# A change to a kernel

A Trainium2 kernel in Tile. Each change is traced through the code before it is run; then its result is given, and at the end why.

## The inputs

From the reference program:

~~~python
D_MODEL = 1024
BATCH = 1
SEQ = 1024
DEPTH = 2
N_A = max(1, DEPTH // 2)
N_B = DEPTH - N_A
D_RNN = 1280
RNN_BLOCKS = 10
RNN_BW = D_RNN // RNN_BLOCKS
CONV_WIDTH = 4
LRU_C = 8.0
N_HEADS = 8
QK_NOPE = 128
QK_ROPE = 64
V_DIM = 128
KV_RANK = 256
Q_RANK = 384
ROPE_THETA = 10000.0
Q_BLOCK = 128
ATTN_SCALE = (QK_NOPE + QK_ROPE) ** -0.5
EPS = 1e-6
kernel_name = "yoco_rglru_mla_hybrid"
_drawn_inputs = setup_inputs
def setup_inputs(seed: int = 0) -> dict:
    key = jax.random.key(seed)
    ks = jax.random.split(key, 24)
    f32 = jnp.float32
    nrm = lambda k, shape, fan_in: jax.random.normal(k, shape, f32) * (fan_in ** -0.5)
    gain = lambda k, shape: 1.0 + 0.02 * jax.random.normal(k, shape, f32)
    small = lambda k, shape: 0.01 * jax.random.normal(k, shape, f32)
    u = jax.random.uniform(ks[8], (N_A, D_RNN), f32, 0.9, 0.999)
    a0 = u ** (1.0 / LRU_C)
    lam = jnp.log(a0) - jnp.log1p(-a0)
    return {
        "x": jax.random.normal(ks[0], (BATCH, SEQ, D_MODEL), f32),
        "norm_a": gain(ks[1], (N_A, D_MODEL)),
        "w_in_a": nrm(ks[2], (N_A, D_MODEL, 2 * D_RNN), D_MODEL),
        "conv_w": nrm(ks[3], (N_A, CONV_WIDTH, D_RNN), CONV_WIDTH),
        "conv_b": small(ks[4], (N_A, D_RNN)),
        "w_rg": nrm(ks[5], (N_A, RNN_BLOCKS, RNN_BW, RNN_BW), RNN_BW),
        "b_rg": small(ks[6], (N_A, D_RNN)),
        "w_ig": nrm(ks[7], (N_A, RNN_BLOCKS, RNN_BW, RNN_BW), RNN_BW),
        "b_ig": small(ks[9], (N_A, D_RNN)),
        "lru_lambda": lam,
        "w_out_a": nrm(ks[10], (N_A, D_RNN, D_MODEL), D_RNN),
        "norm_kv": gain(ks[11], (D_MODEL,)),
        "w_dkv": nrm(ks[12], (D_MODEL, KV_RANK + QK_ROPE), D_MODEL),
        "kv_norm": gain(ks[13], (KV_RANK,)),
        "w_uk": nrm(ks[14], (KV_RANK, N_HEADS, QK_NOPE), KV_RANK),
        "w_uv": nrm(ks[15], (KV_RANK, N_HEADS, V_DIM), KV_RANK),
        "norm_b": gain(ks[16], (N_B, D_MODEL)),
        "w_in_b": nrm(ks[17], (N_B, D_MODEL, Q_RANK + N_HEADS * V_DIM), D_MODEL),
        "q_norm": gain(ks[18], (N_B, Q_RANK)),
        "w_uq": nrm(ks[19], (N_B, Q_RANK, N_HEADS, QK_NOPE + QK_ROPE), Q_RANK),
        "w_out_b": nrm(ks[20], (N_B, N_HEADS * V_DIM, D_MODEL), N_HEADS * V_DIM),
        "final_norm": gain(ks[21], (D_MODEL,)),
    }
def setup_inputs(seed=0):
    import zlib
    import numpy as np
    out = dict(_drawn_inputs(seed))
    spreads = {}
    factors = {'norm_a': 5.453,
     'b_rg': 8.0,
     'b_ig': 8.0,
     'norm_kv': 8.0,
     'kv_norm': 8.0,
     'norm_b': 8.0,
     'q_norm': 8.0,
     'final_norm': 2.748}
    for name, (base, spread) in spreads.items():
        noise = np.random.default_rng([zlib.crc32(name.encode()), seed]).standard_normal(out[name].shape)
        drawn = base * np.exp(spread * noise) if base else spread * noise
        out[name] = __import__('jax').numpy.asarray(drawn.astype(out[name].dtype))
    for name, factor in factors.items():
        out[name] = (out[name] * factor).astype(out[name].dtype)
    return out
~~~

## The kernel

This version passes the check below.

~~~python
from contextlib import ExitStack
import numpy as np
import concourse.bass as bass
import concourse.tile as tile
from concourse import mybir
from concourse.masks import make_identity
F32 = mybir.dt.float32
F32R = mybir.dt.float32r
AF = mybir.ActivationFunctionType
ALU = mybir.AluOpType
AX = mybir.AxisListType
PSUM = bass.MemoryType.PSUM
DRAM = bass.MemoryType.DRAM
S = 1024
D = 1024
NKT = 8
NCT = 10
NH = 8
EPS = 1e-6
SCALE = 192 ** -0.5
NEG = -1e30
P = 128
NPAGES = 36
NSPILL = 4
WPRI = 50
GSIG = 0
PEORD = 0
TLS = 0
DEPQ = "gpsimd"
LOOK = 2
FILL = (1, 1, 1, 1, 1, 1, 1, 1)
PVD = 2
TF = 2
HW = 512
NA, CW, CB, BR, BI, LAM, NKV, KVN, NB, QN, FN, NVEC = 0, 8, 48, 58, 68, 78, 88, 96, 98, 106, 109, 117
def trunk(tc, xT, wina, vecs, wgate, wouta, winc, wuk, wuv, wuq, wuqr, woutb, rope, outT, dbg=None):
    nc = tc.nc
    V, A, T, G = nc.vector, nc.scalar, nc.tensor, nc.gpsimd
    dbg = dbg or {}
    DQ = getattr(nc, DEPQ)
    es = ExitStack()
    if PEORD:
        es.enter_context(tc.manual_schedule(engines={mybir.EngineType.PE}))
    con = es.enter_context(tc.tile_pool(name="con", bufs=1))
    pgs = es.enter_context(tc.tile_pool(name="pgs", bufs=NPAGES))
    wp = es.enter_context(tc.tile_pool(name="wp", bufs=4))
    dp = es.enter_context(tc.tile_pool(name="dp", bufs=1, space=DRAM))
    uid = [0]
    def nm(s):
        uid[0] += 1
        return f"{s}_{uid[0]}"
    def page(dt=F32R):
        return pgs.tile([P, S], dt, tag="pg", name=nm("pg"))
    def f(ap):
        return ap.bitcast(F32)
    def hl(src, hi, lo):
        A.activation(out=hi, in_=src, func=AF.Copy)
        V.tensor_tensor(out=lo, in0=src, in1=f(hi), op=ALU.subtract)
    def wload(src, n, gain=None, tag="w", pool=wp, rb=2, hb=4, pri=True, cast=False):
        with tc.high_priority(offset=WPRI if pri else 0):
            raw = pool.tile([P, n], F32, tag=tag + "r", bufs=rb, name=nm("wr"))
            hi = pool.tile([P, n], F32R, tag=tag + "h", bufs=hb, name=nm("wh"))
            lo = pool.tile([P, n], F32R, tag=tag + "l", bufs=hb, name=nm("wl"))
            nc.sync.dma_start(out=raw, in_=src)
            if gain is not None:
                k = n // P
                r3 = raw.rearrange("p (k m) -> p k m", m=P)
                V.tensor_tensor(out=r3, in0=r3, in1=gain.unsqueeze(2).to_broadcast([P, k, P]), op=ALU.mult)
            if cast:
                G.dma_start(out=hi, in_=src)
                V.tensor_tensor(out=lo, in0=raw, in1=f(hi), op=ALU.subtract)
            else:
                hl(raw, hi, lo)
        return hi, lo
    def wtile(src, nk, gain=None, step=4, cast=False):
        ks = []
        for k0 in range(0, nk, step):
            k1 = min(nk, k0 + step)
            hi, lo = wload(src[:, k0 * P:k1 * P], (k1 - k0) * P, None if gain is None else gain[:, k0:k1], cast=cast)
            for k in range(k1 - k0):
                ks.append((hi[:, k * P:(k + 1) * P], lo[:, k * P:(k + 1) * P]))
        return ks
    def mm3(ps, w, r, first, last):
        T.matmul(out=ps, lhsT=w[0], rhs=r[0], start=first, stop=False)
        T.matmul(out=ps, lhsT=w[0], rhs=r[1], start=False, stop=False)
        T.matmul(out=ps, lhsT=w[1], rhs=r[0], start=False, stop=last)
    def mmt(ps, ws, rs, sl, first=True, last=True):
        n = len(ws)
        for k in range(n):
            mm3(ps, ws[k], (rs[k][0][:, sl], rs[k][1][:, sl]), first and k == 0, last and k == n - 1)
    def hs(h):
        return slice(h * HW, (h + 1) * HW)
    vec = con.tile([P, NVEC], F32, name="vec")
    nc.sync.dma_start(out=vec, in_=vecs)
    tiny = con.tile([P, 1], F32, name="tiny")
    V.memset(tiny, 1e-30)
    onesd = con.tile([P, P], F32, name="onesd")
    V.memset(onesd, 1.0)
    def rstd(acc_half, out, ps, inv, y, u):
        T.matmul(out=ps, lhsT=onesd, rhs=acc_half, start=True, stop=True)
        A.activation(out=y, in_=ps, func=AF.Abs_reciprocal_sqrt, scale=inv)
        V.tensor_tensor(out=u, in0=y, in1=y, op=ALU.mult)
        V.scalar_tensor_tensor(out=u, in0=ps, scalar=inv, in1=u, op0=ALU.mult, op1=ALU.mult)
        V.scalar_tensor_tensor(out=out, in0=u, scalar=-3.0, in1=y, op0=ALU.add, op1=ALU.mult)
    def sumsq(acc, sq, first, n):
        if first:
            V.scalar_tensor_tensor(out=acc, in0=acc, scalar=EPS * n / P, in1=sq, op0=ALU.add, op1=ALU.add)
        else:
            V.tensor_tensor(out=acc, in0=acc, in1=sq, op=ALU.add)
    def byr(out, src, r):
        V.scalar_tensor_tensor(out=out, in0=src, scalar=-0.5, in1=r, op0=ALU.mult, op1=ALU.mult)
    ident = con.tile([P, P], F32, name="ident")
    make_identity(nc, ident)
    mask = con.tile([P, P], F32, name="mask")
    G.memset(mask, 0.0)
    G.affine_select(out=mask, in_=mask, compare_op=ALU.is_ge, fill=NEG, base=0, pattern=[[-1, P]], channel_multiplier=1)
    pr_ = ExitStack()
    rbp = pr_.enter_context(tc.tile_pool(name="rbp", bufs=1))
    pa = ExitStack()
    ta = pa.enter_context(tc.tile_pool(name="ta", bufs=2))
    pp = ExitStack()
    psp = pp.enter_context(tc.tile_pool(name="psp", bufs=8, space=PSUM))
    def tt(dt=F32):
        return ta.tile([P, HW], dt, tag="t", bufs=14, name=nm("t"))
    def pst():
        return psp.tile([P, HW], F32, tag="ps", name=nm("ps"))
    spc = con.tile([P, 2, NCT], F32, name="spc")
    lam = vec[:, LAM:LAM + NCT]
    def softplus():
        tl_ = [con.tile([P, NCT], F32, name=f"sp{i}") for i in range(5)]
        ti = con.tile([P, NCT], mybir.dt.int32, name="spi")
        y, n, fr, p_, q = tl_
        V.tensor_scalar(out=y, in0=lam, scalar1=-1.0, scalar2=None, op0=ALU.mult)
        V.tensor_tensor(out=y, in0=y, in1=lam, op=ALU.min)
        V.tensor_scalar(out=y, in0=y, scalar1=-87.0, scalar2=None, op0=ALU.max)
        V.tensor_scalar(out=n, in0=y, scalar1=1.4426950408889634, scalar2=None, op0=ALU.mult)
        V.tensor_copy(out=ti, in_=n)
        V.tensor_copy(out=n, in_=ti)
        V.scalar_tensor_tensor(out=fr, in0=n, scalar=-0.693359375, in1=y, op0=ALU.mult, op1=ALU.add)
        V.scalar_tensor_tensor(out=fr, in0=n, scalar=2.12194440e-4, in1=fr, op0=ALU.mult, op1=ALU.add)
        c = 1.0
        cs = []
        for k in range(1, 13):
            c /= k
            cs.append(c)
        V.tensor_scalar(out=p_, in0=fr, scalar1=cs[-1], scalar2=None, op0=ALU.mult)
        for k in range(len(cs) - 2, -1, -1):
            V.scalar_tensor_tensor(out=p_, in0=p_, scalar=cs[k], in1=fr, op0=ALU.add, op1=ALU.mult)
        V.tensor_scalar(out=n, in0=n, scalar1=127.0, scalar2=8388608.0, op0=ALU.add, op1=ALU.mult)
        V.tensor_copy(out=ti, in_=n)
        V.scalar_tensor_tensor(out=y, in0=p_, scalar=1.0, in1=ti.bitcast(F32), op0=ALU.add, op1=ALU.mult)
        V.tensor_scalar(out=n, in0=y, scalar1=2.0, scalar2=None, op0=ALU.add)
        V.reciprocal(out=fr, in_=n)
        V.tensor_tensor(out=fr, in0=fr, in1=y, op=ALU.mult)
        V.tensor_tensor(out=q, in0=fr, in1=fr, op=ALU.mult)
        V.tensor_scalar(out=p_, in0=q, scalar1=1.0 / 19, scalar2=None, op0=ALU.mult)
        for k in (17, 15, 13, 11, 9, 7, 5, 3):
            V.scalar_tensor_tensor(out=p_, in0=p_, scalar=1.0 / k, in1=q, op0=ALU.add, op1=ALU.mult)
        V.scalar_tensor_tensor(out=p_, in0=p_, scalar=1.0, in1=fr, op0=ALU.add, op1=ALU.mult)
        V.tensor_scalar(out=n, in0=lam, scalar1=-1.0, scalar2=0.0, op0=ALU.mult, op1=ALU.max)
        V.scalar_tensor_tensor(out=n, in0=p_, scalar=2.0, in1=n, op0=ALU.mult, op1=ALU.add)
        for i, s in enumerate((-8.0, 8.0)):
            V.tensor_scalar(out=spc[:, i, :], in0=n, scalar1=s, scalar2=None, op0=ALU.mult)
    accp = rbp.tile([P, S], F32, tag="rb", bufs=1, name="accp")
    wx, wg, xs, xrs = [], [], [], []
    def xload(k):
        xr = page(F32)
        nc.sync.dma_start(out=xr, in_=xT[:, k, :])
        xrs.append(xr)
    def xsplit(k):
        g = vec[:, NA + k:NA + k + 1]
        xh, xl = page(), page()
        A.activation(out=xh, in_=xrs[k], func=AF.Copy, scale=g)
        V.scalar_tensor_tensor(out=xl, in0=xrs[k], scalar=g, in1=f(xh), op0=ALU.mult, op1=ALU.subtract)
        xs.append((xh, xl))
    def wpart(src, k0):
        hi, lo = wload(src[:, k0 * P:(k0 + 4) * P], 4 * P, pri=False)
        return [(hi[:, k * P:(k + 1) * P], lo[:, k * P:(k + 1) * P]) for k in range(4)]
    warm = pst()
    for i in range(14):
        T.matmul(out=warm[:, 0:P], lhsT=onesd, rhs=onesd, start=True, stop=True)
    xload(0)
    wx += wpart(wina[0], 0)
    xsplit(0)
    xload(1)
    wg += wpart(wina[NCT], 0)
    xsplit(1)
    for k in range(2, NKT):
        xload(k)
    for k in range(2, 4):
        xsplit(k)
    wx += wpart(wina[0], 4)
    wg += wpart(wina[NCT], 4)
    for k in range(4, NKT):
        xsplit(k)
    ps0 = [pst() for _ in range(4)]
    for k in range(NKT):
        for i in range(4):
            mm3(ps0[i], (wx, wg)[i // 2][k], (xs[k][0][:, hs(i % 2)], xs[k][1][:, hs(i % 2)]), k == 0, k == NKT - 1)
    for k in range(NKT):
        if k == 0:
            A.activation(out=accp, in_=xrs[k], func=AF.Square)
        else:
            A.activation(out=xrs[k], in_=xrs[k], func=AF.Square)
            sumsq(accp, xrs[k], k == 1, D)
    rb = accp
    for h in range(2):
        t1, t2 = tt(), tt()
        rstd(accp[:, hs(h)], rb[:, hs(h)], pst(), 1.0 / D, t1, t2)
    softplus()
    ys = []
    def conv(ct, ps):
        cwv = [vec[:, CW + NCT * j + ct:CW + NCT * j + ct + 1] for j in range(4)]
        cbv = vec[:, CB + ct:CB + ct + 1]
        xcs = []
        xb_prev = None
        for h in range(2):
            xb = ta.tile([P, 3 + HW], F32, tag="xb", name=nm("xb"))
            if h == 0:
                V.memset(xb[:, 0:3], 0.0)
            else:
                V.tensor_copy(out=xb[:, 0:3], in_=xb_prev[:, HW:HW + 3])
            byr(xb[:, 3:], ps[h], rb[:, hs(h)])
            xb_prev = xb
            xc = tt()
            A.activation(out=xc, in_=xb[:, 3:], func=AF.Identity, scale=cwv[3], bias=cbv)
            for j in (2, 1, 0):
                V.scalar_tensor_tensor(out=xc, in0=xb[:, j:j + HW], scalar=cwv[j], in1=xc, op0=ALU.mult, op1=ALU.add)
            xch = tt(F32R)
            xcl = tt(F32R)
            hl(xc, xch, xcl)
            xcs.append((xc, xch, xcl))
        return xcs
    def gates_a(ct, wg, pgs_):
        gt = page(F32)
        for h in range(2):
            if pgs_ is None:
                pg = pst()
                mmt(pg, wg, xs, hs(h))
            else:
                pg = pgs_[h]
            gf = gt[:, hs(h)]
            byr(gf, pg, rb[:, hs(h)])
            if GSIG:
                sg = tt()
                A.activation(out=sg, in_=gf, func=AF.Sigmoid)
                V.tensor_tensor(out=gf, in0=gf, in1=sg, op=ALU.mult)
            else:
                A.activation(out=gf, in_=gf, func=AF.Silu)
        return gt
    def rgig(ct, ws, xcs):
        rgh, rgl = ws
        st = []
        for h in range(2):
            xc, xch, xcl = xcs[h]
            pr, pi = pst(), pst()
            mm3(pr, (rgh[:, 0:P], rgl[:, 0:P]), (xch, xcl), True, True)
            mm3(pi, (rgh[:, P:], rgl[:, P:]), (xch, xcl), True, True)
            thr, thi = tt(), tt()
            A.activation(out=thr, in_=pr, func=AF.Sigmoid, bias=vec[:, BR + ct:BR + ct + 1])
            A.activation(out=thi, in_=pi, func=AF.Sigmoid, bias=vec[:, BI + ct:BI + ct + 1])
            V.tensor_tensor(out=xc, in0=xc, in1=thi, op=ALU.mult)
            st.append((xc, thr))
        return st
    def tail(ct, st, gt):
        av = []
        for h in range(2):
            xc, thr = st[h]
            th, a_ = tt(), tt()
            A.activation(out=th, in_=thr, func=AF.Tanh, scale=spc[:, 1, ct:ct + 1])
            A.activation(out=a_, in_=thr, func=AF.Exp, scale=spc[:, 0, ct:ct + 1])
            A.activation(out=thr, in_=a_, func=AF.Square)
            V.scalar_tensor_tensor(out=thr, in0=thr, scalar=1.0, in1=th, op0=ALU.add, op1=ALU.mult)
            av.append(a_)
        yh, yl = page(), page()
        for h in range(2):
            b_, thr = st[h]
            A.activation(out=thr, in_=thr, func=AF.Sqrt, bias=tiny)
            V.tensor_tensor(out=b_, in0=b_, in1=thr, op=ALU.mult)
            V.tensor_tensor_scan(out=b_, data0=av[h], data1=b_, initial=0.0 if h == 0 else st[0][0][:, HW - 1:HW],
                                 op0=ALU.mult, op1=ALU.add)
            gf = gt[:, hs(h)]
            V.tensor_tensor(out=gf, in0=gf, in1=b_, op=ALU.mult)
            hl(gf, yh[:, hs(h)], yl[:, hs(h)])
        ys.append((yh, yl))
    prev = None
    for ct in range(NCT):
        ps = ps0[:2] if ct == 0 else psn
        ws = wload(wgate[ct], 2 * P, tag="s", pool=ta, rb=1, hb=1, cast=True)
        if ct + 1 < NCT:
            wx = wtile(wina[ct + 1], NKT, cast=True)
        else:
            wo = wtile(wouta[0], NCT)
        xcs = conv(ct, ps)
        gt = gates_a(ct, wg, None if ct else ps0[2:])
        if prev is not None:
            tail(*prev)
        if ct + 1 < NCT:
            wg = wtile(wina[NCT + ct + 1], NKT, cast=True)
            psn = [pst(), pst()]
            for h in range(2):
                mmt(psn[h], wx, xs, hs(h))
            prev = (ct, rgig(ct, ws, xcs), gt)
    pso = [pst(), pst()]
    for h in range(2):
        mmt(pso[h], wo[:8], ys, hs(h), last=False)
    tail(ct, rgig(ct, ws, xcs), gt)
    if 'y' in dbg:
        for ct in range(NCT):
            nc.sync.dma_start(out=dbg['y'][ct, 0], in_=f(ys[ct][0]))
            nc.sync.dma_start(out=dbg['y'][ct, 1], in_=f(ys[ct][1]))
    gkv, gb = vec[:, NKV:NKV + NKT], vec[:, NB:NB + NKT]
    order = [(winc[m], NKT, gkv if m < 3 else gb) for m in range(6 + NH)]
    wq_ = []
    def wnext():
        if order:
            wq_.append(wtile(*order.pop(0)))
        return wq_.pop(0)
    x1d = dp.tile([NKT, P, S], F32, name="x1d")
    xs1 = [(page(), page()) for _ in range(NKT)]
    acc1 = rbp.tile([P, S], F32, tag="rb", bufs=1, name="acc1")
    def out_a(dt, h, po):
        xr = ta.tile([P, HW], F32, tag="xb", name=nm("xr"))
        nc.sync.dma_start(out=xr, in_=xT[:, dt, hs(h)])
        x1 = tt()
        V.tensor_tensor(out=x1, in0=po, in1=xr, op=ALU.add)
        hl(x1, xs1[dt][0][:, hs(h)], xs1[dt][1][:, hs(h)])
        DQ.dma_start(out=x1d[dt, :, hs(h)], in_=x1)
        if dt == 0:
            A.activation(out=acc1[:, hs(h)], in_=x1, func=AF.Square)
        else:
            sq = tt()
            A.activation(out=sq, in_=x1, func=AF.Square)
            sumsq(acc1[:, hs(h)], sq, dt == 1, D)
    w1 = wtile(wouta[1], NCT)
    ps1 = [pst(), pst()]
    for h in range(2):
        mmt(ps1[h], w1[:8], ys, hs(h), last=False)
    for dt, w, pp_ in ((0, wo, pso), (1, w1, ps1)):
        for h in range(2):
            mmt(pp_[h], w[8:], ys[8:], hs(h), first=False)
            out_a(dt, h, pp_[h])
    for dt in range(2, NKT):
        w = wtile(wouta[dt], NCT)
        if dt + 1 == NKT:
            wq_.append(wtile(*order.pop(0)))
        for h in range(2):
            po = pst()
            mmt(po, w, ys, hs(h))
            out_a(dt, h, po)
    if 'x1' in dbg:
        for k in range(NKT):
            nc.sync.dma_start(out=dbg['x1'][k, 0], in_=f(xs1[k][0]))
            nc.sync.dma_start(out=dbg['x1'][k, 1], in_=f(xs1[k][1]))
    pa.close()
    pc = ExitStack()
    tcp = pc.enter_context(tc.tile_pool(name="tcp", bufs=2, reuse_waits="tile"))
    cs = tcp.tile([P, S], F32, name="cs", bufs=1)
    sn = tcp.tile([P, S], F32, name="sn", bufs=1)
    nc.sync.dma_start(out=cs, in_=rope[0])
    nc.sync.dma_start(out=sn, in_=rope[1])
    def lowrank(n):
        return ([(page(), page()) for _ in range(n)], [page(F32) for _ in range(n)],
                [tcp.tile([P, HW], F32, tag=f"acc{h}", name=nm("acc"), bufs=1) for h in range(2)])
    def raw_in(st, j, h, ps):
        _, ts, acc = st
        t = ts[j][:, hs(h)]
        byr(t, ps, r1[:, hs(h)])
        if j == 0:
            A.activation(out=acc[h], in_=t, func=AF.Square)
        else:
            sq = tcp.tile([P, HW], F32, tag="t1", name=nm("sq"))
            A.activation(out=sq, in_=t, func=AF.Square)
            sumsq(acc[h], sq, j == 1, P * len(ts))
    def normed(st, gcol, fac):
        out, ts, acc = st
        n = len(ts)
        gs = tcp.tile([P, n], F32, tag="gs", name=nm("gs"))
        V.tensor_scalar(out=gs, in0=vec[:, gcol:gcol + n], scalar1=-0.5 * fac, scalar2=None, op0=ALU.mult)
        for h in range(2):
            t1 = tcp.tile([P, HW], F32, tag="t1", name=nm("t1"))
            t2 = tcp.tile([P, HW], F32, tag="t2", name=nm("t2"))
            rstd(acc[h], acc[h], pst(), 1.0 / (P * n), t1, t2)
            for j in range(n):
                t = ts[j][:, hs(h)]
                V.scalar_tensor_tensor(out=t, in0=t, scalar=gs[:, j:j + 1], in1=acc[h], op0=ALU.mult, op1=ALU.mult)
                hl(t, out[j][0][:, hs(h)], out[j][1][:, hs(h)])
        return out
    r1 = acc1
    skv = lowrank(2)
    pk = [[pst(), pst()] for _ in range(2)]
    for j in range(2):
        w = wnext()
        if j == 0:
            for h in range(2):
                mmt(pk[j][h], w[:7], xs1, hs(h), last=False)
            for h in range(2):
                mmt(pk[j][h], w[7:], xs1[7:], hs(h), first=False)
        else:
            for h in range(2):
                mmt(pk[j][h], w, xs1, hs(h))
    for h in range(2):
        t1 = tcp.tile([P, HW], F32, tag="t1", name=nm("t1"))
        t2 = tcp.tile([P, HW], F32, tag="t2", name=nm("t2"))
        rstd(acc1[:, hs(h)], r1[:, hs(h)], pst(), 1.0 / D, t1, t2)
    for j in range(2):
        for h in range(2):
            raw_in(skv, j, h, pk[j][h])
    sgn = con.tile([P, 1], F32, name="sgn")
    for j in range(4):
        V.memset(sgn[32 * j:32 * j + 32, :], -1.0 if j % 2 == 0 else 1.0)
    w = wnext()
    R1, R2 = page(), page()
    for h in range(2):
        ps = pst()
        mmt(ps, w, xs1, hs(h))
        ta_ = tcp.tile([P, HW], F32, tag="ka", name=nm("ka"))
        tb_ = tcp.tile([P, HW], F32, tag="kb", name=nm("kb"))
        byr(ta_, ps, r1[:, hs(h)])
        for j in range(4):
            i = j ^ 1
            DQ.dma_start(out=tb_[32 * j:32 * j + 32, :], in_=ta_[32 * i:32 * i + 32, :])
        V.tensor_tensor(out=ta_, in0=ta_, in1=cs[:, hs(h)], op=ALU.mult)
        V.scalar_tensor_tensor(out=tb_, in0=tb_, scalar=sgn, in1=sn[:, hs(h)], op0=ALU.mult, op1=ALU.mult)
        V.tensor_tensor(out=ta_, in0=ta_, in1=tb_, op=ALU.add)
        hl(ta_, R1[:, hs(h)], R2[:, hs(h)])
    ckv = normed(skv, KVN, 1.0)
    sq_ = lowrank(3)
    for j in range(3):
        w = wnext()
        for h in range(2):
            ps = pst()
            mmt(ps, w, xs1, hs(h))
            raw_in(sq_, j, h, ps)
    gd = dp.tile([NH, P, S], F32, name="gd")
    def gate_b(j):
        w = wnext()
        gt = page(F32)
        for h in range(2):
            ps = pst()
            mmt(ps, w, xs1, hs(h))
            g = gt[:, hs(h)]
            byr(g, ps, r1[:, hs(h)])
            t = tcp.tile([P, HW], F32, tag="t1", name=nm("tg"))
            A.activation(out=t, in_=g, func=AF.Sigmoid)
            V.tensor_tensor(out=g, in0=g, in1=t, op=ALU.mult)
        DQ.dma_start(out=gd[j], in_=gt)
    gate_b(0)
    cq = normed(sq_, QN, SCALE)
    gate_b(1)
    qsd = dp.tile([4, 2 * P, S], F32, name="qsd")
    for g in range(2):
        wa, wb = wtile(wuqr[2 * g], 3), wtile(wuqr[2 * g + 1], 3)
        for h in range(2):
            pA, pB = pst(), pst()
            mmt(pA, wa, cq, hs(h))
            mmt(pB, wb, cq, hs(h))
            for c, (o1, o2, op) in enumerate(((cs, sn, ALU.subtract), (sn, cs, ALU.add))):
                t1 = tcp.tile([P, HW], F32, tag="t1", name=nm("t1"))
                t2 = tcp.tile([P, HW], F32, tag="t2", name=nm("t2"))
                V.tensor_tensor(out=t1, in0=pA, in1=o1[:, hs(h)], op=ALU.mult)
                V.tensor_tensor(out=t2, in0=pB, in1=o2[:, hs(h)], op=ALU.mult)
                V.tensor_tensor(out=t1, in0=t1, in1=t2, op=op)
                th = tcp.tile([P, HW], F32R, tag="th", name=nm("th"))
                tl = tcp.tile([P, HW], F32R, tag="tl", name=nm("tl"))
                hl(t1, th, tl)
                DQ.dma_start(out=qsd[c, g * P:(g + 1) * P, hs(h)], in_=f(th))
                DQ.dma_start(out=qsd[2 + c, g * P:(g + 1) * P, hs(h)], in_=f(tl))
    for j in range(2, NH):
        gate_b(j)
    pc.close()
    pr_.close()
    pp.close()
    pt = ExitStack()
    tp = pt.enter_context(tc.tile_pool(name="tp", bufs=2, reuse_waits="tile"))
    pss = pt.enter_context(tc.tile_pool(name="pss", bufs=2, space=PSUM, reuse_waits="tile"))
    def pm():
        return pss.tile([P, HW], F32, tag="pm", bufs=4, name=nm("pm"))
    vt = {}
    def kqv(hd):
        wk, wq = wtile(wuk[hd], 2), wtile(wuq[hd], 3)
        k, q = (page(), page()), (page(), page())
        qs = tp.tile([P, S], F32R, tag="qs", name=nm("qs"))
        for c in range(4):
            nc.sync.dma_start(out=f(qs[32 * c:32 * c + 32, :]), in_=qsd[c, 32 * hd:32 * hd + 32, :])
        def proj(w, src, dst, h):
            ps = pm()
            mmt(ps, w, src, hs(h))
            hl(ps, dst[0][:, hs(h)], dst[1][:, hs(h)])
        work = [lambda a=a, h=h: proj(*a, h) for a in ((wq, cq, q), (wk, ckv, k)) for h in range(2)]
        if hd % 2 == 0:
            uh, ul = wload(wuv[hd // 2], 512)
            v = [(page(), page()) for _ in range(2)]
            vt[hd // 2] = v
            def vals(sp):
                ps = pm()
                for sb in range(2):
                    o = ps[:, sb * 256:(sb + 1) * 256]
                    c0 = (sp * 2 + sb) * P
                    for kt in range(2):
                        ch, cl = ckv[kt][0][:, c0:c0 + P], ckv[kt][1][:, c0:c0 + P]
                        u = slice(kt * 256, (kt + 1) * 256)
                        T.matmul(out=o, lhsT=ch, rhs=uh[:, u], start=kt == 0, stop=False)
                        T.matmul(out=o, lhsT=ch, rhs=ul[:, u], start=False, stop=False)
                        T.matmul(out=o, lhsT=cl, rhs=uh[:, u], start=False, stop=kt == 1)
                t = v[sp // 2]
                sl = slice((sp % 2) * HW, (sp % 2 + 1) * HW)
                hl(ps, t[0][:, sl], t[1][:, sl])
            work += [lambda sp=sp: vals(sp) for sp in range(4)]
        return (k, q, qs), work
    def scores(hd, qb, k, q, qs):
        nk = (qb + 1) * P
        ps = pss.tile([P, S], F32, tag="s", name=nm("s"))
        ql = slice(qb * P, nk)
        o = P if nk == 5 * P else 0
        sc = ps[:, o:o + nk]
        for c0, c1 in ((0, min(nk, HW - o)), (HW - o, nk)):
            if c0 >= c1:
                continue
            c = slice(c0, c1)
            T.matmul(out=sc[:, c], lhsT=q[0][:, ql], rhs=k[0][:, c], start=True, stop=False)
            T.matmul(out=sc[:, c], lhsT=q[0][:, ql], rhs=k[1][:, c], start=False, stop=False)
            T.matmul(out=sc[:, c], lhsT=q[1][:, ql], rhs=k[0][:, c], start=False, stop=False)
            T.matmul(out=sc[:, c], lhsT=qs[:, ql], rhs=R1[:, c], start=False, stop=False)
            T.matmul(out=sc[:, c], lhsT=qs[:, ql], rhs=R2[:, c], start=False, stop=True)
        V.tensor_tensor(out=sc[:, ql], in0=sc[:, ql], in1=mask, op=ALU.add)
        m = tp.tile([P, 1], F32, tag="m", bufs=4, name=nm("m"))
        V.tensor_reduce(out=m, in_=sc, axis=AX.X, op=ALU.max, negate=True)
        p_ = page(F32)
        l = tp.tile([P, 1], F32, tag="l", bufs=4, name=nm("l"))
        A.activation(out=p_[:, 0:nk], in_=sc, func=AF.Exp, bias=m, accum_out=l)
        V.reciprocal(out=l, in_=l)
        V.tensor_scalar(out=p_[:, 0:nk], in0=p_[:, 0:nk], scalar1=l, scalar2=None, op0=ALU.mult)
        return p_
    def transposes(qb, p_, pts):
        for b0 in range(0, qb + 1, 4):
            b1 = min(qb + 1, b0 + 4)
            ps = pm()
            for b in range(b0, b1):
                T.transpose(out=ps[:, (b - b0) * P:(b - b0 + 1) * P], in_=p_[:, b * P:(b + 1) * P], identity=ident)
            th, tl = pts[b0 // 4]
            c = (qb % 4) * P
            src = ps[:, 0:(b1 - b0) * P].rearrange("p (k q) -> p k q", q=P)
            hl(src, th[:, 0:b1 - b0, c:c + P], tl[:, 0:b1 - b0, c:c + P])
    def pv(hd, g, pts):
        ps = pm()
        v = vt[hd // 2]
        nb = 4 * (g + 1)
        for b in range(nb):
            c = slice(max(0, b - 4 * g) * P, HW)
            vs = slice((b % 4) * 256 + (hd % 2) * P, (b % 4) * 256 + (hd % 2) * P + P)
            vh, vl = v[b // 4][0][:, vs], v[b // 4][1][:, vs]
            th, tl = pts[b // 4][0][:, b % 4, c], pts[b // 4][1][:, b % 4, c]
            T.matmul(out=ps[:, c], lhsT=vh, rhs=th, start=b == 0, stop=False)
            T.matmul(out=ps[:, c], lhsT=vh, rhs=tl, start=False, stop=False)
            T.matmul(out=ps[:, c], lhsT=vl, rhs=th, start=False, stop=b == nb - 1)
        y = gates[hd][:, hs(g)]
        V.tensor_tensor(out=y, in0=ps, in1=y, op=ALU.mult)
        if hd < NSPILL and g == 1:
            DQ.dma_start(out=gd[hd], in_=gates[hd])
    gates = []
    ysb = [None] * NH
    def ysplit(hd):
        if hd < NSPILL:
            gates[hd] = page(F32)
            nc.sync.dma_start(out=gates[hd], in_=gd[hd])
        yh, yl = page(), page()
        for h in range(2):
            hl(gates[hd][:, hs(h)], yh[:, hs(h)], yl[:, hs(h)])
        ysb[hd] = (yh, yl)
    heads, work = {}, []
    heads[0], work = kqv(0)
    for wk in work:
        wk()
    work = []
    items = [(hd, qb) for hd in range(NH) for qb in range(8)]
    pend = {}
    pts = {}
    late = []
    for i in range(LOOK):
        pend[items[i]] = scores(*items[i], *heads[0])
    for i, (hd, qb) in enumerate(items):
        if qb == 0:
            gt = page(F32)
            nc.sync.dma_start(out=gt, in_=gd[hd])
            gates.append(gt)
            if hd + 1 < NH:
                heads[hd + 1], work = kqv(hd + 1)
        if i + LOOK < len(items):
            nh = items[i + LOOK]
            if nh[1] == 0:
                while work:
                    work.pop(0)()
            pend[nh] = scores(*nh, *heads[nh[0]])
        for _ in range(FILL[qb]):
            if work:
                work.pop(0)()
        g = qb // 4
        if qb % 4 == 0:
            pts[hd, g] = [tuple(tp.tile([P, 4, HW], F32R, tag=f"pt{i}", name=nm("pt")) for i in range(2)) for _ in range(g + 1)]
        transposes(qb, pend.pop((hd, qb)), pts[hd, g])
        if qb % 4 == 3:
            late.append((i, hd, g, pts.pop((hd, g))))
        if late and i - late[0][0] >= PVD:
            pv(*late.pop(0)[1:])
        if hd == NH - 1 and qb < NH - 1:
            ysplit(qb)
    while late:
        pv(*late.pop(0)[1:])
    if 'y2' in dbg:
        for j in range(NH):
            nc.sync.dma_start(out=dbg['y2'][j], in_=gates[j] if j >= NSPILL else gd[j])
    ysplit(NH - 1)
    wob = []
    for dt in range(NKT):
        wh, wl = page(), page()
        for c in range(2):
            raw = wp.tile([P, HW], F32, tag="wr", bufs=2, name=nm("wr"))
            nc.sync.dma_start(out=raw, in_=woutb[dt, :, hs(c)])
            hl(raw, wh[:, hs(c)], wl[:, hs(c)])
        wob.append([(wh[:, k * P:(k + 1) * P], wl[:, k * P:(k + 1) * P]) for k in range(NKT)])
    pt.close()
    pd = ExitStack()
    td = pd.enter_context(tc.tile_pool(name="td", bufs=2, reuse_waits="tile"))
    psd = pd.enter_context(tc.tile_pool(name="psd", bufs=8, space=PSUM, reuse_waits="tile"))
    fn = td.tile([P, NKT], F32, name="fn", bufs=1)
    V.tensor_scalar(out=fn, in0=vec[:, FN:FN + NKT], scalar1=-0.5, scalar2=None, op0=ALU.mult)
    for c0, n in ((0, 512), (512, 256), (768, 256)):
        c = slice(c0, c0 + n)
        x2s = []
        acc = td.tile([P, n], F32, tag="acc", name=nm("acc"))
        for dt in range(NKT):
            po = psd.tile([P, HW], F32, tag="ps", name=nm("po"))[:, 0:n]
            mmt(po, wob[dt], ysb, c)
            x2 = td.tile([P, n], F32, tag="x2", name=nm("x2"), bufs=10)
            nc.sync.dma_start(out=x2, in_=x1d[dt, :, c])
            V.tensor_tensor(out=x2, in0=po, in1=x2, op=ALU.add)
            if dt == 0:
                A.activation(out=acc, in_=x2, func=AF.Square)
            else:
                sq = td.tile([P, n], F32, tag="sq", name=nm("sq"))
                A.activation(out=sq, in_=x2, func=AF.Square)
                sumsq(acc, sq, dt == 1, D)
            x2s.append(x2)
        t1 = td.tile([P, n], F32, tag="t1", name=nm("t1"))
        t2 = td.tile([P, n], F32, tag="t2", name=nm("t2"))
        rstd(acc, acc, psd.tile([P, HW], F32, tag="ps", name=nm("po"))[:, 0:n], 1.0 / D, t1, t2)
        for dt in range(NKT):
            V.scalar_tensor_tensor(out=x2s[dt], in0=x2s[dt], scalar=fn[:, dt:dt + 1], in1=acc, op0=ALU.mult, op1=ALU.mult)
            nc.sync.dma_start(out=outT[dt, :, c], in_=x2s[dt])
    pd.close()
    es.close()
def layouts(i):
    a = {k: np.asarray(v) for k, v in i.items()}
    c = np.ascontiguousarray
    def tiles(w, mt):
        k, m = w.shape
        return c(w.reshape(k // P, P, m // mt, mt).transpose(2, 1, 0, 3).reshape(m // mt, P, -1))
    def cols(v):
        return v.reshape(-1, P).T
    o = {}
    o["xT"] = c(a["x"][0].T.reshape(NKT, P, S).transpose(1, 0, 2))
    o["wina"] = tiles(a["w_in_a"][0], P)
    vec = [cols(a["norm_a"][0])] + [cols(a["conv_w"][0][j]) for j in range(4)]
    vec += [cols(a[n][0]) for n in ("conv_b", "b_rg", "b_ig", "lru_lambda")]
    vec += [cols(a["norm_kv"]), cols(a["kv_norm"]), cols(a["norm_b"][0]), cols(a["q_norm"][0]), cols(a["final_norm"])]
    o["vecs"] = c(np.concatenate(vec, axis=1))
    o["wgate"] = c(np.concatenate([a["w_rg"][0], a["w_ig"][0]], axis=2))
    o["wouta"] = tiles(a["w_out_a"][0], P)
    dkv, inb = a["w_dkv"], a["w_in_b"][0]
    o["winc"] = tiles(np.concatenate([dkv, dkv[:, 256:], inb], axis=1), P)
    o["wuk"] = tiles(a["w_uk"].reshape(256, -1), P)
    o["wuv"] = tiles(a["w_uv"].reshape(256, -1), 256)
    uq = a["w_uq"][0]
    o["wuq"] = tiles(c(uq[:, :, :128]).reshape(384, -1), P)
    r = uq[:, :, 128:].reshape(384, 2, 4, 2, 32).transpose(0, 1, 3, 2, 4)
    o["wuqr"] = tiles(c(r).reshape(384, 512), P)
    o["woutb"] = tiles(a["w_out_b"][0], P)
    inv = (10000.0 ** (-np.arange(0, 64, 2) / 64.0)).astype(np.float32)
    ang = np.arange(S, dtype=np.float32)[None, :] * np.tile(inv, 4)[:, None]
    o["rope"] = c(np.stack([np.cos(ang), np.sin(ang)]).astype(np.float32))
    return o
def kernel(**inputs):
    import concourse.bacc as _bacc
    from concourse.bass_utils import run_bass_kernel_spmd as _run
    arrays = layouts(inputs)
    nc = _bacc.Bacc("TRN2", target_bir_lowering=False, num_devices=1)
    args = [nc.dram_tensor(n, v.shape, mybir.dt.from_np(v.dtype), kind="ExternalInput").ap() for n, v in arrays.items()]
    out = nc.dram_tensor("outT", (NKT, P, S), F32, kind="ExternalOutput").ap()
    with tile.TileContext(nc, schedule_with_timeline_sim=bool(TLS)) as tc:
        trunk(tc, *args, out)
    r = _run(nc, [arrays], core_ids=[0])
    y = r.results[0]["outT"].reshape(D, S)
    return np.ascontiguousarray(y.T)[None]
~~~

## The check

Each version is built for the chip and then run in the instruction-level simulator with its race detector on. The run must end, and the outputs must be finite and agree with the reference within bounds. A version can fail by a data race, a semaphore race, a deadlock, NaN or inf, wrong values, a read of memory that it has not written, or a refusal by the build. The simulator fills memory that was never written with NaN and refuses most reads of bytes that still belong to an earlier tile. Tile gives a tile its slot at its first write; tiles of one tag take their slots in the order in which the code first writes them, while other ready work may be reordered; a deadlock over slots is found when the kernel is built. The race detector takes semaphore waits and drains, with what follows from them, as order. Queue order serves between TensorE's matmuls and transposes, except in the row-tile case below; on another engine it does not order a compute instruction's write after an earlier compute instruction's read, whatever the distance. It also counts as data races, when nothing orders them, two engines on one PSUM bank and 32-partition quadrant, reads included; two matmuls from different row tiles of one tiling mode into one bank and quadrant; and two Pool instructions in which different Q7 cores both read or both write the same 16 partitions, the cores being counted from each operand's start partition. A wait on an engine's compute instruction covers its earlier compute instructions. Most reads of SBUF or PSUM bytes last written under another tensor's name are refused, padding included.

## Change 1, to the kernel above

~~~diff
--- before.py
+++ after.py
@@ -24,6 +24,8 @@
 NSPILL = 4
 WPRI = 50
 GSIG = 0
+WOUT_AT = (0, 2, 4)
+DPART = ((0, 0, 2), (0, 2, 4), (0, 4, 6), (1, 0, 2), (1, 2, 4), (1, 4, 6))
 PEORD = 0
 TLS = 0
 DEPQ = "gpsimd"
@@ -96,8 +98,15 @@
     V.memset(tiny, 1e-30)
     onesd = con.tile([P, P], F32, name="onesd")
     V.memset(onesd, 1.0)
-    def rstd(acc_half, out, ps, inv, y, u):
-        T.matmul(out=ps, lhsT=onesd, rhs=acc_half, start=True, stop=True)
+    onesr = con.tile([P, P], F32R, name="onesr")
+    V.tensor_copy(out=onesr, in_=onesd)
+    def rstd(acc_half, out, ps, inv, y, u, parts=None):
+        if parts is None:
+            T.matmul(out=ps, lhsT=onesd, rhs=acc_half, start=True, stop=True)
+        else:
+            hl(acc_half, *parts)
+            T.matmul(out=ps, lhsT=onesr, rhs=parts[0], start=True, stop=False)
+            T.matmul(out=ps, lhsT=onesr, rhs=parts[1], start=False, stop=True)
         A.activation(out=y, in_=ps, func=AF.Abs_reciprocal_sqrt, scale=inv)
         V.tensor_tensor(out=u, in0=y, in1=y, op=ALU.mult)
         V.scalar_tensor_tensor(out=u, in0=ps, scalar=inv, in1=u, op0=ALU.mult, op1=ALU.mult)
@@ -359,6 +368,8 @@
     sn = tcp.tile([P, S], F32, name="sn", bufs=1)
     nc.sync.dma_start(out=cs, in_=rope[0])
     nc.sync.dma_start(out=sn, in_=rope[1])
+    def parts2():
+        return [tcp.tile([P, HW], F32R, tag=t, name=nm(t)) for t in ("th", "tl")]
     def lowrank(n):
         return ([(page(), page()) for _ in range(n)], [page(F32) for _ in range(n)],
                 [tcp.tile([P, HW], F32, tag=f"acc{h}", name=nm("acc"), bufs=1) for h in range(2)])
@@ -380,7 +391,7 @@
         for h in range(2):
             t1 = tcp.tile([P, HW], F32, tag="t1", name=nm("t1"))
             t2 = tcp.tile([P, HW], F32, tag="t2", name=nm("t2"))
-            rstd(acc[h], acc[h], pst(), 1.0 / (P * n), t1, t2)
+            rstd(acc[h], acc[h], pst(), 1.0 / (P * n), t1, t2, parts2())
             for j in range(n):
                 t = ts[j][:, hs(h)]
                 V.scalar_tensor_tensor(out=t, in0=t, scalar=gs[:, j:j + 1], in1=acc[h], op0=ALU.mult, op1=ALU.mult)
@@ -402,7 +413,7 @@
     for h in range(2):
         t1 = tcp.tile([P, HW], F32, tag="t1", name=nm("t1"))
         t2 = tcp.tile([P, HW], F32, tag="t2", name=nm("t2"))
-        rstd(acc1[:, hs(h)], r1[:, hs(h)], pst(), 1.0 / D, t1, t2)
+        rstd(acc1[:, hs(h)], r1[:, hs(h)], pst(), 1.0 / D, t1, t2, parts2())
     for j in range(2):
         for h in range(2):
             raw_in(skv, j, h, pk[j][h])
@@ -473,7 +484,7 @@
     pp.close()
     pt = ExitStack()
     tp = pt.enter_context(tc.tile_pool(name="tp", bufs=2, reuse_waits="tile"))
-    pss = pt.enter_context(tc.tile_pool(name="pss", bufs=2, space=PSUM, reuse_waits="tile"))
+    pss = es.enter_context(tc.tile_pool(name="pss", bufs=2, space=PSUM, reuse_waits="tile"))
     def pm():
         return pss.tile([P, HW], F32, tag="pm", bufs=4, name=nm("pm"))
     vt = {}
@@ -556,18 +567,34 @@
             T.matmul(out=ps[:, c], lhsT=vl, rhs=th, start=False, stop=b == nb - 1)
         y = gates[hd][:, hs(g)]
         V.tensor_tensor(out=y, in0=ps, in1=y, op=ALU.mult)
+        if g == 0:
+            ysb[hd] = (page(), page())
+        hl(y, ysb[hd][0][:, hs(g)], ysb[hd][1][:, hs(g)])
         if hd < NSPILL and g == 1:
-            DQ.dma_start(out=gd[hd], in_=gates[hd])
+            for i in range(2):
+                DQ.dma_start(out=ysd[hd, i], in_=f(ysb[hd][i]))
     gates = []
     ysb = [None] * NH
-    def ysplit(hd):
-        if hd < NSPILL:
-            gates[hd] = page(F32)
-            nc.sync.dma_start(out=gates[hd], in_=gd[hd])
-        yh, yl = page(), page()
-        for h in range(2):
-            hl(gates[hd][:, hs(h)], yh[:, hs(h)], yl[:, hs(h)])
-        ysb[hd] = (yh, yl)
+    ysd = dp.tile([NSPILL, 2, P, S], F32, name="ysd")
+    def yload(hd):
+        ysb[hd] = (page(), page())
+        for i in range(2):
+            nc.sync.dma_start(out=f(ysb[hd][i]), in_=ysd[hd, i])
+    wob = []
+    def wout(dt):
+        w = (page(), page())
+        for c in range(2):
+            raw = wp.tile([P, HW], F32, tag="wr", bufs=2, name=nm("wr"))
+            nc.sync.dma_start(out=raw, in_=woutb[dt, :, hs(c)])
+            if c == 0:
+                G.dma_start(out=w[0], in_=woutb[dt])
+            V.tensor_tensor(out=w[1][:, hs(c)], in0=raw, in1=f(w[0][:, hs(c)]), op=ALU.subtract)
+        wob.append([(w[0][:, k * P:(k + 1) * P], w[1][:, k * P:(k + 1) * P]) for k in range(NKT)])
+    ahead = {}
+    def dpart(dt, k0, k1):
+        if k0 == 0:
+            ahead[dt] = pm()
+        mmt(ahead[dt], wob[dt][k0:k1], ysb[k0:k1], hs(0), first=k0 == 0, last=False)
     heads, work = {}, []
     heads[0], work = kqv(0)
     for wk in work:
@@ -586,13 +613,15 @@
             gates.append(gt)
             if hd + 1 < NH:
                 heads[hd + 1], work = kqv(hd + 1)
+            else:
+                work = [lambda a=a: dpart(*a) for a in DPART]
         if i + LOOK < len(items):
             nh = items[i + LOOK]
-            if nh[1] == 0:
+            if nh[1] == 0 and nh[0]:
                 while work:
                     work.pop(0)()
             pend[nh] = scores(*nh, *heads[nh[0]])
-        for _ in range(FILL[qb]):
+        for _ in range(FILL[qb] if hd + 1 < NH or qb else 0):
             if work:
                 work.pop(0)()
         g = qb // 4
@@ -603,37 +632,44 @@
             late.append((i, hd, g, pts.pop((hd, g))))
         if late and i - late[0][0] >= PVD:
             pv(*late.pop(0)[1:])
-        if hd == NH - 1 and qb < NH - 1:
-            ysplit(qb)
+        if hd == NH - 1:
+            for j in range(2 * qb, min(2 * qb + 2, NSPILL)):
+                yload(j)
+            if qb in WOUT_AT:
+                wout(len(wob))
     while late:
         pv(*late.pop(0)[1:])
-    if 'y2' in dbg:
-        for j in range(NH):
-            nc.sync.dma_start(out=dbg['y2'][j], in_=gates[j] if j >= NSPILL else gd[j])
-    ysplit(NH - 1)
-    wob = []
-    for dt in range(NKT):
-        wh, wl = page(), page()
-        for c in range(2):
-            raw = wp.tile([P, HW], F32, tag="wr", bufs=2, name=nm("wr"))
-            nc.sync.dma_start(out=raw, in_=woutb[dt, :, hs(c)])
-            hl(raw, wh[:, hs(c)], wl[:, hs(c)])
-        wob.append([(wh[:, k * P:(k + 1) * P], wl[:, k * P:(k + 1) * P]) for k in range(NKT)])
+    while work:
+        work.pop(0)()
+    for dt in range(len(wob), NKT):
+        wout(dt)
     pt.close()
     pd = ExitStack()
     td = pd.enter_context(tc.tile_pool(name="td", bufs=2, reuse_waits="tile"))
-    psd = pd.enter_context(tc.tile_pool(name="psd", bufs=8, space=PSUM, reuse_waits="tile"))
     fn = td.tile([P, NKT], F32, name="fn", bufs=1)
     V.tensor_scalar(out=fn, in0=vec[:, FN:FN + NKT], scalar1=-0.5, scalar2=None, op0=ALU.mult)
+    def final(c, n, x2s, acc):
+        t1 = td.tile([P, n], F32, tag="t1", name=nm("t1"))
+        t2 = td.tile([P, n], F32, tag="t2", name=nm("t2"))
+        rstd(acc, acc, pm()[:, 0:n], 1.0 / D, t1, t2)
+        for dt in range(NKT):
+            V.scalar_tensor_tensor(out=x2s[dt], in0=x2s[dt], scalar=fn[:, dt:dt + 1], in1=acc, op0=ALU.mult, op1=ALU.mult)
+            nc.sync.dma_start(out=outT[dt, :, c], in_=x2s[dt])
+    todo = None
     for c0, n in ((0, 512), (512, 256), (768, 256)):
         c = slice(c0, c0 + n)
         x2s = []
         acc = td.tile([P, n], F32, tag="acc", name=nm("acc"))
         for dt in range(NKT):
-            po = psd.tile([P, HW], F32, tag="ps", name=nm("po"))[:, 0:n]
-            mmt(po, wob[dt], ysb, c)
-            x2 = td.tile([P, n], F32, tag="x2", name=nm("x2"), bufs=10)
+            x2 = td.tile([P, n], F32, tag="x2", name=nm("x2"), bufs=12)
             nc.sync.dma_start(out=x2, in_=x1d[dt, :, c])
+            k0 = 0
+            if c0 == 0 and dt in ahead:
+                po = ahead[dt]
+                k0 = max(a[2] for a in DPART if a[0] == dt)
+            else:
+                po = pm()[:, 0:n]
+            mmt(po, wob[dt][k0:], ysb[k0:], c, first=k0 == 0)
             V.tensor_tensor(out=x2, in0=po, in1=x2, op=ALU.add)
             if dt == 0:
                 A.activation(out=acc, in_=x2, func=AF.Square)
@@ -642,12 +678,10 @@
                 A.activation(out=sq, in_=x2, func=AF.Square)
                 sumsq(acc, sq, dt == 1, D)
             x2s.append(x2)
-        t1 = td.tile([P, n], F32, tag="t1", name=nm("t1"))
-        t2 = td.tile([P, n], F32, tag="t2", name=nm("t2"))
-        rstd(acc, acc, psd.tile([P, HW], F32, tag="ps", name=nm("po"))[:, 0:n], 1.0 / D, t1, t2)
-        for dt in range(NKT):
-            V.scalar_tensor_tensor(out=x2s[dt], in0=x2s[dt], scalar=fn[:, dt:dt + 1], in1=acc, op0=ALU.mult, op1=ALU.mult)
-            nc.sync.dma_start(out=outT[dt, :, c], in_=x2s[dt])
+            if dt == 1 and todo:
+                final(*todo)
+        todo = (c, n, x2s, acc)
+    final(*todo)
     pd.close()
     es.close()
 def layouts(i):
~~~

### Trace

1. Hunks in order.
- `WOUT_AT`, `DPART`: new constants.
- `rstd`: new `onesr` (F32R, pool `con`), optional `parts` path with `hl` and two matmuls.
- `parts2`: two `tcp` tiles, tags `th`, `tl`, 2 slots each.
- `normed` and the `acc1` norm pass `parts2()`.
- `pss` moves from `pt` to `es`; tags `s` (2 × 2 banks), `pm` (4 × 1 bank).
- `pv` now splits `y` into `ysb[hd]` pages and spills heads 0–3 to the new DRAM tile `ysd`; `yload`, `wout`, `dpart`, `ahead` replace `ysplit`.
- Head 7's `work` becomes the six `dpart` calls; the drain condition gains `nh[0]`; no fill at (7,0).
- Head 7: `yload`, `wout`; remaining `wout` after the loop.
- `psd` removed; `po` comes from `pm`; `x2` bufs 10 → 12; `final` deferred through `todo`.

2. `rstd` with parts. `hl(acc_half, *parts)` writes both tiles in full before the matmuls. `start=True` then `start=False` sum ones·hi + ones·lo in one bank. Both operands are F32R, as in `mm3`. `out` aliases `acc_half` but is written last, after `ps` is complete. Each `th`/`tl` pair is freed by its two matmuls, so two slots suffice. `onesr` is written by `tensor_copy` before any use.

3. Pool order. `tp` (on `pt`) opens, then `pss` (on `es`). `pt.close()` now releases `tp` while the later-opened `pss` is live. They are different memories. Whether the builder requires a strict close order is not printed. PSUM: 2×2 + 4 = 8 banks, unchanged, with `psp` closed before and `psd` gone.

4. Python order on head 7 (i = 56..63). `late` timing: entry added at qb 3 or 7, popped two steps later. So `pv(6,1)` runs at qb=1, `pv(7,0)` at qb=5, `pv(7,1)` after the loop.
- qb0: no fill; `yload(0)`, `yload(1)`; `wout(0)`.
- qb1: `dpart(0,0,2)` reads `wob[0]`, `ysb[0:2]`, both present; `yload(2)`, `yload(3)`.
- qb2: `dpart(0,2,4)`; `wout(1)`.
- qb3: `dpart(0,4,6)` reads `ysb[4]`, `ysb[5]` half 0, written by `pv`.
- qb4: `dpart(1,0,2)`, `wob[1]` exists; `wout(2)`.
- qb5, qb6: rest of dt=1.
`ysd[0..3]` is written by `DQ.dma_start` at each `pv(hd,1)`, after both halves are split, long before `yload`. `nh[0]` is never 0 when `nh[1]==0` inside the loop, so that edit changes nothing.

5. Accumulation. `ahead[dt]` gets `first` only at `k0 == 0`; the final loop resumes at `k0 = 6` with `first=False` over heads 6, 7 and `c = hs(0)`. Each tile owns its bank, so no other `start=True` clears its bits. The sum covers heads 0–7.

6. `pm` slots. `ahead[0]` holds one from qb1, `ahead[1]` one from qb4, leaving two. Do the others need more than one at a time? Each `transposes` tile is freed by its `hl` into `pts`; each `pv` tile by `V.tensor_tensor(out=y, in0=ps, in1=y)`. At qb4 the `hl` of the b0=4 transpose needs the third `pt` tile, whose slot belongs to `pts[7,0]`, freed by `pv(7,0)`. That hl holds one `pm` slot. qb5's first transpose takes the other, and its `hl` writes `pts[7,1][0]`, already slotted, so it frees. qb5's second transpose then takes it, and its `hl` writes `pts[7,1][1]`.

7. Check of step 6's count. Tags `pt0`, `pt1` have `bufs=2`. `pts[hd,0]` takes one tile per tag, `pts[hd,1]` two. At qb4, `pts[7,0]` holds slot A until `pv(7,0)`; `pts[7,1][0]` takes slot B (freed by `pv(6,1)`); `pts[7,1][1]` needs A. So both b0=4 transposes, at qb4 and qb5, cannot be evacuated before `pv(7,0)` has run its matmuls. Each holds a `pm` slot.

8. `pv(7,0)` begins with `ps = pm()`. `pm` first writes in code order: …`ahead[0]` (qb1), …, `ahead[1]` (qb4 fill, before `transposes`), T4a, T4b, T5a, T5b, then `pv(7,0)` (after `transposes` at qb5, since 61 − 59 ≥ `PVD`). Tiles of one tag are first written in code order, so `pv(7,0)` gets its slot only after T5b has one.
- Passing kernel: T4b and T5b hold two of four slots, T4a and T5a come and go, and `pv` takes a free one. This agrees with `bufs=4` passing.
- New kernel: `ahead[0]`, `ahead[1]`, T4b and T5b hold all four.

9. Can any of the four be released? `ahead[0]` is last read in the final loop, after `mmt(po, wob[dt][6:], ysb[6:], …)`, which reads `ysb[7]`, written inside `pv(7,0)`. `ahead[1]` likewise. T4b and T5b are read by `hl(src, th[...], tl[...])` into `pts[7,1][1]`, whose first write waits for slot A; slot A is released by the matmuls of `pv(7,0)`; B is held by `pts[7,1][0]` until `pv(7,1)`, later still in `pm` order. The cycle: `pv(7,0)` needs a `pm` slot, and every holder needs `pv(7,0)`. No reordering of ready work breaks it, since the first-write order of `pm` is fixed.

10. Deferred `final`. `x2` has 12 slots: chunk 0 holds 8, chunk 1's dt 0, 1 make 10 before `final(chunk 0)` is traced; the rest are freed by the stores. `acc` has 2 slots; the third waits on `final(chunk 0)`, which does not depend on it. `todo` is reassigned after each chunk and each is finalised once. No cycle here.

11. Pages. At head 7, qb4: `R1`,`R2` 2, k/q 4, `vt[3]` 4, gate 1, `ysb[0..6]` 14, `wob[0..2]` 6, score pages about 3: 34 of 36. In the final phase 16 + 16 = 32. Tight but within the count.

12. `wout`. The GpSimd DMA into F32R `w[0]` is a cast, which the Trainium skill, "DMA: Bandwidth & Descriptors", assigns to the GpSimd queue only; it is issued there and covers the whole page at `c == 0`, before both subtracts read it. `yload` writes through `f(...)` under the tile's own name, F32 to F32 on the sync queue.

13. Weighing. Values, operands and first reads close. The pool close order of step 3 is the only open build question and rests on unprinted code. The slot cycle of steps 8–9 follows from printed lines and holds on every schedule: four `pm` slots taken by `ahead[0]`, `ahead[1]` and the two b0=4 transposes, all waiting on `pv(7,0)`. The build is expected to report this as a deadlock over slots.

Verdict before the run: it deadlocks (chance of passing: 7 in 100).

### Result

The version deadlocked.

~~~text
DeadlockException: Deadlock detected!
Tile pt_1457_7341 (needed by I-7352, InstActivation from kernel.py::59) is waiting for a slot of tag 'pt0' of pool 'tp' (bufs=2); all of that tag's slots are held by pt_1414_7156, pt_1455_7339.
Tile wr_1485_7490 (needed by I-7491, InstDMACopy from kernel.py::588) is waiting for a slot of tag 'wr' of pool 'wp' (bufs=2); all of that tag's slots are held by wr_1481_7481, wr_1482_7485.
Tile pm_1471_7400 (needed by I-7401, InstMatmult from kernel.py::565) is waiting for a slot of tag 'pm' of pool 'pss' (bufs=4); all of that tag's slots are held by pm_1429_7193, pm_1454_7332, pm_1460_7350, pm_1470_7395.
If the tiles on a line above must be live at the same time, raise bufs= for their tag or give some of them another tag.
  line 724, in kernel: with tile.TileContext(nc, schedule_with_timeline_sim=bool(TLS)) as tc:
~~~

## Trying a fix

Steps 8 and 9 found this. `pm_1471_7400` is `pv(7,0)`'s; the four holders are `ahead[0]`, `ahead[1]` and both `b0=4` transposes, waiting for `pt_1457_7341`. The `wr` line likely follows from it. The repair delays `ahead[1]` until `pv(7,0)` has its bank, keeping `dpart`.

~~~diff
--- before.py
+++ after.py
@@ -622,5 +622,5 @@
                     work.pop(0)()
             pend[nh] = scores(*nh, *heads[nh[0]])
-        for _ in range(FILL[qb] if hd + 1 < NH or qb else 0):
+        for _ in range(FILL[qb] if hd + 1 < NH or qb not in (0, 4, 5) else 0):
             if work:
                 work.pop(0)()
~~~

At `pv(7,0)` only `ahead[0]` and two `b0=4` transposes are held, leaving one `pm` slot. `ahead[1]` follows at `qb` 6; its last part runs in `while work`, before the final loop. Pages stay at or below 36 by count. SBUF in the last phase, about 207 KiB with twelve `x2` slots, is tight, and races hidden behind the deadlock remain possible, but the operands and accumulation order are unchanged, so passing is likely. Chance of passing: 85 in 100.

The patched version passed the check.

The run confirms that keeping `ahead[1]` back until `pv(7,0)` has its bank removes the cycle, and no further fault showed; the patched version was not run on a chip. The patch cures the fault. It gives up the `dpart` fills at `qb` 4 and 5, so `dpart(1,4,6)` now comes after the loop. The page and SBUF totals in the forecast are estimates that the pass does not measure.

## Why change 1 failed

The deciding rule comes from the check's text: tiles of one tag are first written in the order in which the code writes them, and a deadlock over slots is found at build. A tile whose use must free a blocked holder may therefore not come, in that order, after tiles that hold every slot of its tag until it has run. Before the change nothing kept a `pm` slot across the loop, so two stayed free beside the blocked transposes.

On a chip. The build stops while the instructions are being ordered, so no program exists and nothing reaches a chip.

The trace in hindsight. Steps 7 to 9 decided it, and they hold.

Step 3's close order rested on unprinted builder code; the patched version keeps `pss` on `es` with `pt.close()` first and passes, so that doubt is settled. Step 11's "score pages about 3" was an estimate; the message names no wait on tag `pg`. The trace did not foresee the `wr` line of the message.

To carry over. When a change holds tiles of a rotating tag open across a loop, list that tag's first writes in code order on the trips concerned. Check that the instruction which releases a blocked holder, here through another tag's slot, gets its own slot before the held and blocked tiles fill `bufs`.
